# A change to a kernel

A Trainium2 kernel in raw Bass. Each change is traced through the code before it is run; then its result is given, and at the end why.

## The inputs

From the reference program:

~~~python
D_MODEL = 1024
BATCH = 1
SEQ = 256
DEPTH = 2
RET_HEADS = 4
RET_DK = 64
RET_DV = 64
RET_CHUNK = 128
ROPE_BASE = 10000.0
RWKV_HEADS = 6
RWKV_HEAD = 64
RWKV_W = RWKV_HEADS * RWKV_HEAD
DECAY_LORA = 64
AAA_LORA = 64
GATE_LORA = 128
RWKV_GN_EPS = 64e-5
GLA_HEADS = 4
GLA_DK = 48
GLA_DV = 96
GLA_GATE_LORA = 16
GLA_GATE_NORMALIZER = 16.0
GLA_CHUNK = 64
D_MIX = RET_HEADS * RET_DV + RWKV_W + GLA_HEADS * GLA_DV
PEER_HEADS = 8
PEER_NKEYS = 128
PEER_NEXPERTS = PEER_NKEYS * PEER_NKEYS
PEER_QDIM = 256
PEER_QHALF = PEER_QDIM // 2
PEER_TOPK = 16
PEER_BLOCK = 128
NORM_EPS = 1e-6
HEAD_NORM_EPS = 1e-5
RET_SIZES = (RET_HEADS * RET_DK, RET_HEADS * RET_DK, RET_HEADS * RET_DV, RET_HEADS * RET_DV)
RWKV_SIZES = (RWKV_W, RWKV_W, RWKV_W, DECAY_LORA, AAA_LORA, GATE_LORA)
GLA_SIZES = (GLA_HEADS * GLA_DK, GLA_HEADS * GLA_DK, GLA_HEADS * GLA_DV, GLA_GATE_LORA, GLA_HEADS * GLA_DV)
GROUP_SIZES = (sum(RET_SIZES), sum(RWKV_SIZES), sum(GLA_SIZES))
def setup_inputs(seed: int = 0) -> dict:
    key = jax.random.key(seed)
    ks = iter(jax.random.split(key, 32))
    nrm = lambda shape, scale: jax.random.normal(next(ks), shape, jnp.float32) * scale
    L = DEPTH
    return {
        "x": nrm((BATCH, SEQ, D_MODEL), 1.0),
        "norm_mix": 1.0 + nrm((L, D_MODEL), 0.02),
        "norm_ffn": 1.0 + nrm((L, D_MODEL), 0.02),
        "norm_final": 1.0 + nrm((D_MODEL,), 0.02),
        "w_in": nrm((L, D_MODEL, D_IN), D_MODEL ** -0.5),
        "w_out": nrm((L, D_MIX, D_MODEL), D_MIX ** -0.5),
        "rwkv_mu": jax.random.uniform(next(ks), (L, sum(RWKV_SIZES)), jnp.float32),
        "rwkv_w_up": nrm((L, DECAY_LORA, RWKV_W), 0.5 * DECAY_LORA ** -0.5),
        "rwkv_w_bias": jax.random.uniform(next(ks), (L, RWKV_W), jnp.float32, -6.0, 1.0),
        "rwkv_a_up": nrm((L, AAA_LORA, RWKV_W), AAA_LORA ** -0.5),
        "rwkv_a_bias": nrm((L, RWKV_W), 0.5),
        "rwkv_g_up": nrm((L, GATE_LORA, RWKV_W), GATE_LORA ** -0.5),
        "rwkv_k_k": 0.85 + nrm((L, RWKV_W), 0.1),
        "rwkv_k_a": 1.0 + nrm((L, RWKV_W), 0.1),
        "rwkv_r_k": nrm((L, RWKV_HEADS, RWKV_HEAD), 0.1),
        "rwkv_ln_w": 1.0 + nrm((L, RWKV_W), 0.02),
        "rwkv_ln_b": nrm((L, RWKV_W), 0.02),
        "gla_gk_up": nrm((L, GLA_GATE_LORA, GLA_HEADS * GLA_DK), GLA_GATE_LORA ** -0.5),
        "gla_gk_bias": nrm((L, GLA_HEADS * GLA_DK), 0.5),
        "gla_norm_w": 1.0 + nrm((L, GLA_HEADS * GLA_DV), 0.02),
        "peer_w_q": nrm((L, D_MODEL, PEER_HEADS * PEER_QDIM), D_MODEL ** -0.5),
        "peer_sub_keys": nrm((L, PEER_HEADS, 2, PEER_NKEYS, PEER_QHALF), PEER_QHALF ** -0.5),
        "peer_u": nrm((L, PEER_NEXPERTS, D_MODEL), D_MODEL ** -0.5),
        "peer_v": nrm((L, PEER_NEXPERTS, D_MODEL), PEER_TOPK ** -0.5),
    }
def setup_inputs(seed=0):
    import zlib
    import numpy as np
    out = dict(_drawn_inputs(seed))
    spreads = {}
    factors = {'norm_final': 9.046,
     'rwkv_ln_w': 2.903,
     'rwkv_ln_b': 3.049,
     'gla_norm_w': 2.971,
     'norm_ffn': 3.118}
    for name, (base, spread) in spreads.items():
        noise = np.random.default_rng([zlib.crc32(name.encode()), seed]).standard_normal(out[name].shape)
        drawn = base * np.exp(spread * noise) if base else spread * noise
        out[name] = __import__('jax').numpy.asarray(drawn.astype(out[name].dtype))
    for name, factor in factors.items():
        out[name] = (out[name] * factor).astype(out[name].dtype)
    return out
~~~

## The kernel

This version passes the check below. Parts that the changes do not touch are left out, as marked.

~~~python
from contextlib import ExitStack
import numpy as np
import concourse.bass as bass
from concourse import mybir
F32 = mybir.dt.float32
F32R = mybir.dt.float32r
U32 = mybir.dt.uint32
F16 = mybir.dt.float16
I32 = mybir.dt.int32
ALU = mybir.AluOpType
ACT = mybir.ActivationFunctionType
AX = mybir.AxisListType
P = 128
S = 256
NT = S // P
D = 1024
DC = D // P
L = 2
NH = 6
# ... lines 20 to 23 left out
N_IN = 15
N_CH = 8
N_OUT = 4
OUT_CHUNKS = [0, 1, 5, 6, 7, 2, 3, 4]
N_EARLY = 5
PH, TOPK, NKEYS = 8, 16, 128
NEG = -3.0e38
N_BODY, EXP_BODY, FREE, QB = 32, 7, 9, 10
# ... lines 32 to 34 left out
SCRATCH = 75
# ... lines 36 to 46 stand in the diff
NC = sum(CAND_ROWS)
ROW_AT = np.concatenate([[0], np.cumsum(CAND_ROWS)[:-1]])
C_MIX, C_FFN, C_MU, C_WB, C_AB, C_KK, C_KA, C_RK, C_GB = 0, 8, 16, 27, 30, 33, 36, 39, 42
N_COLS = 44
W_WA, W_G, W_GK = 0, 384, 768
N_SMALL = 1024
K_ID, K_IOTA = 0, 128
N_CONST = 256
# ... lines 55 to 64 left out
def trunk(nc, x_in, w_in, w_out, cols, small, rows, norm_final, w_q, keys, u_t, v_t, const, xconst, out):
    with ExitStack() as ctx:
# ... lines 67 to 69 left out
        def sem(name, per_layer=True):
            s = ctx.enter_context(nc.semaphore(name))
            if per_layer:
                layer_sems.append(s)
            return s
        X = sb("x_res", [P, NT, D])
        HT = sb("h_t", [P, DC, S])
        HTH = sb("h_t_hi", [P, DC, S], F32R)
        HTL = sb("h_t_lo", [P, DC, S], F32R)
        RING = sb("w_ring", [P, 2, 2048])
        EH = sb("expert_hi", [P, 4, 512], F32R)
        EL = sb("expert_lo", [P, 4, 512], F32R)
        AH = sb("act_hi", [P, 2, S], F32R)
        AL = sb("act_lo", [P, 2, S], F32R)
        KONST = sb("const_sb", [P, N_CONST])
        ROWC = sb("row_consts", [P, 2, TOPK])
        COLS = sb("cols_sb", [P, N_COLS])
# ... lines 87 to 90 left out
        HOTX = sb("hot_extra", [P, 1024])
        STAT = sb("stat", [P, 96])
        BIGW = 128 * S
        BIG = sb("big", [P, BIGW])
        PS = ctx.enter_context(nc.psum_tensor("ps", [P, 8, 512], F32))
        ident = KONST[:, K_ID:K_ID + 128]
        iota = KONST[:, K_IOTA:K_IOTA + 128]
        used = [0]
        def big(n):
            a = used[0]
            used[0] += n
            assert used[0] <= BIGW, used[0]
            return BIG[:, a:a + n]
        XC = big(N_XCONST)
        HN = big(NT * D).rearrange("p (t d) -> p t d", t=NT)
# ... lines 106 to 143 left out
        RSQ = HOTX[:, 0:512].rearrange("p (t n) -> p t n", t=NT)
        GSQ = GX.rearrange("p s b n -> p (s b n)")[:, 0:768].rearrange("p (t n) -> p t n", t=NT)
        XB = TT.rearrange("p u n -> p (u n)")[:, 0:768].rearrange("p (k n) -> p k n", k=NT)
# ... lines 147 to 154 stand in the diff
        assert used[0] % S == 0
        STAGE1 = used[0] // S
        VAL = big(32 * 16).rearrange("p (u n) -> p u n", u=32)
# ... lines 158 to 162 left out
        ht_flat = HT[:, :, :].rearrange("p c n -> p (c n)")
        TOPV, POS, PICK, GATE, I1F, I2F, PICKI, COLN = (ht_flat[:, 256 * i:256 * (i + 1)].rearrange("p (u n) -> p u n", u=16) for i in range(8))
        ACTS = BIG[:, :].rearrange("p (e t) -> p e t", t=S)
# ... lines 166 to 183 stand in the diff
        cum_ready, exp_ready = sem("cum_ready"), sem("exp_ready")
# ... lines 185 to 205 left out
        rwkv_affine = sem("rwkv_affine")
# ... lines 207 to 215 stand in the diff
        uring = [sem("u0_landed"), sem("u1_landed")]
        u_lo_pool = sem("u_lo_pool")
        u_hi, u_lo, u_done, u_act = sem("u_hi"), sem("u_lo"), sem("u_done"), sem("u_act")
        stage1_done, ones_ready, u_mul = sem("stage1_done"), sem("ones_ready"), sem("u_mul")
# ... lines 220 to 226 stand in the diff
            return w_lo, 4 * i + m + 1
# ... lines 228 to 240 stand in the diff
            if m in D_MANY:
                return u_lo, 2 * (FREE - 1) + 6 * (j - FREE) + D_MANY.index(m) + 1
            return u_lo_pool, 8 + 6 * (FREE - 1) + 2 * (j - FREE) + P_FEW.index(m) + 1
        block = ctx.enter_context(nc.Block())
        early = layer_sems[:layer_sems.index(sc_out) + 1]
        @block.sync
# ... lines 247 to 269 stand in the diff
                        sp.wait_ge(*u_lows_made(4 * i + 2, j - 1, few))
                        sp.wait_ge(*u_lows_made(4 * i + 3, j - 1, few))
                        sp.dma_start(RING[:, i, :], u_t[l, 2 * j + i]).then_inc(uring[i], 16)
                for i in range(2):
                    sp.wait_ge(u_lo_pool, 4 * i + 4)
# ... lines 275 to 282 left out
                for i in range(2):
                    sp.wait_ge(*u_lows_made(4 * i + 2, N_BODY - 1, False))
                    sp.wait_ge(*u_lows_made(4 * i + 3, N_BODY - 1, False))
                    sp.dma_start(RING[:, i, :], v_t[l, i]).then_inc(vring[i], 16)
                with sp.Fori(1, 32) as j:
# ... lines 288 to 296 stand in the diff
                        sp.sem_clear(s)
                sp.sem_inc(go, 1)
            sp.dma_start(FROW, norm_final.partition_broadcast(P)).then_inc(final_row, 16)
            for t in range(NT):
                sp.wait_ge(y_ready, t + 1)
                sp.dma_start(out[0, t * P:(t + 1) * P, :], YOUT[:, t, :]).then_inc(stored, 16)
            sp.wait_ge(stored, 16 * NT)
# ... lines 304 to 317 stand in the diff
                    w_lo_m = EL[:, m, :].rearrange("p (c n) -> p c n", c=4)
# ... lines 319 to 324 stand in the diff
                    mm.then_inc(w_done, 1)
            def split_rows(i, bank, half):
                for t in range(NT) if half is None else [half]:
                    o = PS[:, bank, t * 256:(t + 1) * 256]
                    for m in range(4):
                        pe.wait_ge(*lows_made(i, m))
                        w_hi_m = EH[:, m, :].rearrange("p (c n) -> p c n", c=2)
                        w_lo_m = EL[:, m, :].rearrange("p (c n) -> p c n", c=2)
                        for c in range(2):
                            d = 2 * m + c
                            h_hi, h_lo = HTH[:, d, t * P:(t + 1) * P], HTL[:, d, t * P:(t + 1) * P]
                            pe.matmul(o, h_hi, w_hi_m[:, c, :], start=d == 0, stop=False)
                            pe.matmul(o, h_hi, w_lo_m[:, c, :], start=False, stop=False)
                            mm = pe.matmul(o, h_lo, w_hi_m[:, c, :], start=False, stop=d == DC - 1)
                        if t == NT - 1:
                            mm.then_inc(w_done, 1)
# ... lines 341 to 362 stand in the diff
                for c in range(CT):
# ... lines 364 to 558 left out
            def out_product(i, t, f):
                n = N_IN + i // 2
                pe.wait_ge(ring_landed[n % 2], 16 * (n // 2))
                w = RING[:, n % 2, :].rearrange("p (c n) -> p c n", c=2)
                return pe.matmul(PS[:, 4 + 2 * t + f, :], OT[:, i, t * P:(t + 1) * P], w[:, i % 2, f * 512:(f + 1) * 512],
                                 start=i == 0, stop=i == DC - 1, skip_group_check=True)
            def out_group_used(g):
                pe.wait_ge(res_done, g + 1)
                pe.sem_inc(ring_free, 1)
            def project_out():
                pe.wait_ge(chunk_o_out, 2)
                for i in range(N_EARLY):
# ... lines 571 to 573 left out
                    if i in (1, 3):
                        mm.then_inc(res_done, 1)
                        out_group_used(i // 2)
# ... lines 577 to 616 stand in the diff
                            pe.wait_ge(sc_out, m + 1)
# ... lines 618 to 624 stand in the diff
                pe.wait_ge(sel_ready, 1)
                for i, src in enumerate((I1F, I2F, GATE)):
# ... lines 627 to 629 left out
            def u_half(m, j, few):
# ... lines 631 to 644 left out
                w_hi = EH[:, m % 4, :].rearrange("p (c n) -> p c n", c=4)
                w_lo = EL[:, m % 4, :].rearrange("p (c n) -> p c n", c=4)
# ... lines 647 to 666 left out
            def v_half(m, j, first):
                e, f = m // 2, m % 2
                pe.wait_ge(v_lo, 8 * j + m + 1)
                pe.wait_ge(a_lo, 4 * j + e + 1)
                for t in range(NT):
                    o = PS[:, 2 * t + f, :]
                    a_hi_t, a_lo_t = AH[:, e % 2, t * P:(t + 1) * P], AL[:, e % 2, t * P:(t + 1) * P]
                    start = first and e == 0
                    pe.matmul(o, a_hi_t, EH[:, m % 4, :], start=start, stop=False, skip_group_check=True)
# ... lines 676 to 685 stand in the diff
                group(4)
# ... lines 687 to 729 left out
                group(14)
                units()
# ... lines 732 to 738 stand in the diff
                pe.sem_inc(passed, 1)
                with pe.Fori(1, FREE) as j:
# ... lines 741 to 747 left out
                with pe.Fori(QB, N_BODY - 1) as j:
                    u_and_quads(j, (1, 4, 6))
# ... lines 750 to 761 stand in the diff
            def link(ins):
# ... lines 763 to 794 stand in the diff
# ... lines 795 to 802 left out
                elif g < 12:
                    ins = act.copy(ZRET[:, :, (g - 8) * 256:(g - 7) * 256], ps)
# ... lines 805 to 815 stand in the diff
                if first and m < 4:
                    act.wait_ge(w_done, 4 * len(SPLIT) - 3 + m)
                else:
                    act.wait_ge(u_done, 8 * j + m - 3)
                act.copy(EH[:, m % 4, :], RING[:, m // 4, (m % 4) * 512:(m % 4 + 1) * 512]).then_inc(u_hi, 1)
# ... lines 821 to 884 left out
            def a_split(e, j, first):
# ... lines 886 to 888 left out
                else:
                    if first and e == 2:
                        act.wait_ge(u_mul, 2 + 128 - LATE)
                    act.wait_ge(v_done, 8 * j + 2 * e - 2)
# ... lines 893 to 907 stand in the diff
                        act.activation(SIGA[:, c, 0, :], PS[:, 4 + c // 2, o], ACT.Sigmoid, bias=COLS[:, C_WB + c:C_WB + c + 1]).then_inc(sig_ready, 1)
                        act.activation(SIGA[:, c, 1, :], PS[:, 6 + c // 2, o], ACT.Sigmoid, bias=COLS[:, C_AB + c:C_AB + c + 1]).then_inc(sig_ready, 1)
# ... lines 910 to 1007 left out
                for t in range(NT):
                    act.wait_ge(ot_done, t + 1)
                    act.copy(OT[:, 0:4, t * P:(t + 1) * P], PS[:, 2 * t, :].rearrange("p (c n) -> p c n", c=4))
                    act.copy(OT[:, 4, t * P:(t + 1) * P], PS[:, 2 * t + 1, 0:P]).then_inc(ot_out, 1)
                act.wait_ge(var_ready, 1)
                act.activation(STAT[:, 44:56], STAT[:, 32:44], ACT.Sqrt).then_inc(sd_ready, 1)
                for t in range(NT):
# ... lines 1015 to 1033 stand in the diff
                            u_split(m, 0, True)
                    for m in range(4):
                        act.wait_ge(sc_done, 4 * t + m + 1)
                        act.copy(SC[:, 16 * t + 4 * m:16 * t + 4 * m + 4, :], PS[:, 4 + m, :].rearrange("p (b n) -> p b n", b=4)).then_inc(sc_out, 1)
                u_body(0)
                act.sem_inc(passed, 1)
                with act.Fori(1, EXP_BODY) as j:
                    u_body(j)
# ... lines 1042 to 1058 left out
                for i in range(3):
                    act.wait_ge(sel_done, i + 1)
                    src = PS[:, i, 0:S]
# ... lines 1062 to 1077 left out
                u_and_gates(N_BODY - 1, 0, True)
                for m in range(4, 8):
# ... lines 1080 to 1085 stand in the diff
                            a_split(m // 2, j, False)
# ... lines 1087 to 1098 stand in the diff
            for t in range(NT):
                dve.wait_ge(x_landed[t], 16)
            steps = [0]
            def link(ins):
# ... lines 1103 to 1131 stand in the diff
                link(dve.tensor_tensor(TMP[:, 0:2, :], r[:, :, 0:256], r[:, :, 1:257], ALU.subtract))
# ... lines 1133 to 1140 left out
            def col(n, c):
# ... lines 1142 to 1461 left out
            def u_and_gated(j, quads, next_quads, last):
# ... lines 1463 to 1490 left out
                u_muls(2, j, q + quads)
# ... lines 1492 to 1556 stand in the diff
                gates()
# ... lines 1558 to 1577 left out
                with dve.Fori(1, 32) as j:
                    for m in range(8):
# ... lines 1580 to 1597 stand in the diff
            def u_lows(m, j):
                pool.wait_ge(u_hi, 8 * j + m + 1)
                pool.tensor_tensor(EL[:, m % 4, :], RING[:, m // 4, (m % 4) * 512:(m % 4 + 1) * 512], EH[:, m % 4, :].bitcast(F32), ALU.subtract).then_inc(u_lo_pool, 1)
            steps = [0]
            def link(ins):
                steps[0] += 1
                ins.then_inc(pool_step, 1)
                pool.wait_ge(pool_step, steps[0])
# ... lines 1606 to 1621 left out
            def finish_heads(dst, heads, w, at, gate):
# ... lines 1623 to 1625 left out
                link(pool.tensor_tensor(dst, dst, gate, ALU.mult))
            for i in range(TOPK):
# ... lines 1628 to 1633 stand in the diff
                pool.wait_ge(proj_out, 8)
# ... lines 1635 to 1669 left out
                with pool.Fori(QB, N_BODY) as j:
# ... lines 1671 to 1677 stand in the diff
    const[:, K_IOTA:K_IOTA + P] = np.arange(P)
# ... lines 1679 to 1701 left out
def lay_out(a):
# ... lines 1703 to 1717 left out
    w_in = chunked(np.concatenate([*rw, gkd, np.zeros((L, D, 112), f), head_pad(w[:, :, g0:g0 + 192]), head_pad(w[:, :, g0 + 192:g0 + 384]),
                                   w[:, :, 0:1024], w[:, :, g0 + 384:g0 + 768], w[:, :, g0 + 784:g0 + 1168]], -1))
    w_out = a["w_out"].reshape(L, DC, P, D)[:, OUT_CHUNKS].reshape(L, N_OUT, 2, P, D)
    w_out = np.ascontiguousarray(w_out.transpose(0, 1, 3, 2, 4)).reshape(L, N_OUT, P, 2 * D)
# ... lines 1722 to 1734 left out
    keys = np.ascontiguousarray(a["peer_sub_keys"].reshape(L, 16, P, P).transpose(0, 3, 1, 2)).reshape(L, P, 2048)
# ... lines 1736 to 1751 left out
~~~

## The check

Each version is built for the chip and then run in the instruction-level simulator with its race detector on. The run must end, and the outputs must be finite and agree with the reference within bounds. A version can fail by a data race, a semaphore race, a deadlock, NaN or inf, wrong values, a read of memory that it has not written, or a refusal by the build. The simulator fills memory that was never written with NaN and refuses most reads of bytes that still belong to an earlier tile. The race detector takes semaphore waits and drains, with what follows from them, as order. Queue order serves between TensorE's matmuls and transposes, except in the row-tile case below; on another engine it does not order a compute instruction's write after an earlier compute instruction's read, whatever the distance. It also counts as data races, when nothing orders them, two engines on one PSUM bank and 32-partition quadrant, reads included; two matmuls from different row tiles of one tiling mode into one bank and quadrant; and two Pool instructions in which different Q7 cores both read or both write the same 16 partitions, the cores being counted from each operand's start partition. A wait on an engine's compute instruction covers its earlier compute instructions. Most reads of SBUF or PSUM bytes last written under another tensor's name are refused, padding included.

## Change 1, to the kernel above

~~~diff
--- before.py
+++ after.py
@@ -36,11 +36,9 @@
 GATE_SCALE = 2.0 ** 15
 D_FEW, P_MANY = (2, 6), (0, 1, 3, 4, 5, 7)
 D_MANY, P_FEW = (0, 1, 2, 4, 5, 6), (3, 7)
-KEY_LOAD = N_IN + N_OUT
-N_RING = KEY_LOAD + 1 + PH
-IN_SPLIT, Q_SPLIT = range(1, N_IN), range(1, PH)
-SPLIT = [*IN_SPLIT, *(KEY_LOAD + 1 + g for g in Q_SPLIT)]
-WHOLE = [n for n in range(N_RING) if n not in SPLIT and n != KEY_LOAD]
+Q_LOAD = N_IN + N_OUT
+N_RING = Q_LOAD + PH
+SPLIT = [*range(N_IN), *range(Q_LOAD, N_RING)]
 LOG_DECAY_SCALE = -float(np.exp(-0.5))
 NORM_EPS, HEAD_EPS, GN_EPS = 1e-6, 1e-5, 64e-5
 CAND_ROWS = [TOPK // (i + 1) for i in range(TOPK)]
@@ -147,8 +145,7 @@
         OT = HT
         used[0] = 0
         QT = big(16 * S).rearrange("p (b n) -> p b n", b=16)
-        HNF = big(NT * D).rearrange("p (t d) -> p t d", t=NT)
-        KEYS = big(16 * P).rearrange("p (b n) -> p b n", b=16)
+        KEYS = BIG[:, 4096:6144]
         used[0] = SCRATCH * S
         SC = big(NT * 2048).rearrange("p (u n) -> p u n", u=32)
         SC2 = big(2048).rearrange("p (u n) -> p u n", u=16)
@@ -166,18 +163,20 @@
         HOT = [v.bitcast(F16).rearrange("p (m n) -> p m n", m=16) for v in (ht_flat[:, 0:1024], ht_flat[:, 1024:2048], HOTX[:, :])]
         GATEH = HOTX[:, 0:128].bitcast(F16)
         DECODE = PS[:, 0:4, :].rearrange("p b n -> p (b n)").rearrange("p (m u n) -> p m u n", m=8, u=16)
+        DIAG = HOTX[:, 768:1024].rearrange("p (t n) -> p t n", t=NT)
+        SQUARES = [HN, BIG[:, 0:NT * D].rearrange("p (t d) -> p t d", t=NT)]
         FROW = BIG[:, 0:D]
         YOUT = BIG[:, D:D + NT * D].rearrange("p (t d) -> p t d", t=NT)
         const_landed = sem("const_landed", False)
         rows_made = sem("rows_made", False)
         x_landed = [sem("x0_landed", False), sem("x1_landed", False)]
         go = sem("layer_go", False)
-        first_landed = sem("first_landed", False)
+        first_landed, second_landed = sem("first_landed", False), sem("second_landed", False)
         params_landed, ring0_landed, ring1_landed = sem("params_landed"), sem("ring0_landed"), sem("ring1_landed")
-        ring_free, keys_copied = sem("ring_free"), sem("keys_copied")
+        ring_free, keys_landed = sem("ring_free"), sem("keys_landed")
         sumsq_ready, rms_ready, rstd_ready, rstd_turned = sem("sumsq_ready"), sem("rms_ready"), sem("rstd_ready"), sem("rstd_turned")
-        h_ready, h_turned, ht_ready = sem("h_ready"), sem("h_turned"), sem("ht_ready")
-        proj_done, proj_out = sem("proj_done"), sem("proj_out")
+        diag_ready, h_turned, h_hi, h_lo = sem("diag_ready"), sem("h_turned"), sem("h_hi"), sem("h_lo")
+        proj_out = sem("proj_out")
         mixed = sem("mixed")
         zeros_ready = sem("zeros_ready")
         tanh_ready, lora_done, sig_ready = sem("tanh_ready"), sem("lora_done"), sem("sig_ready")
@@ -207,9 +206,8 @@
         mix_ready, rwkv_ready = sem("mix_ready"), sem("rwkv_ready")
         ot_done, ot_out = sem("ot_done"), sem("ot_out")
         res_done, res_out = sem("res_done"), sem("res_out")
-        split_ready = sem("split_ready")
         w_hi, w_lo, w_done = sem("w_hi"), sem("w_lo"), sem("w_done")
-        q_done, q_out, sc_done, sc_out = sem("q_done"), sem("q_out"), sem("sc_done"), sem("sc_out")
+        q_out, sc_done, sc_out = sem("q_out"), sem("sc_done"), sem("sc_out")
         passed, arrived = sem("passed"), sem("layer_arrived")
         dve_step, act_step, pool_step = sem("dve_step"), sem("act_step"), sem("pool_step")
         gdiff_ready, gexp_ready, sel_ready, sel_done, sel_out = sem("gdiff_ready"), sem("gexp_ready"), sem("sel_ready"), sem("sel_done"), sem("sel_out")
@@ -220,7 +218,7 @@
         hot_eq, hot_gate, quad_done, quad_out = (sem(n) for n in ("hot_eq", "hot_gate", "quad_done", "quad_out"))
         vring = [sem("v0_landed"), sem("v1_landed")]
         v_hi, v_lo, a_hi, a_lo, v_done = sem("v_hi"), sem("v_lo"), sem("a_hi"), sem("a_lo"), sem("v_done")
-        peer_out = sem("peer_out")
+        v_top, peer_out = sem("v_top"), sem("peer_out")
         final_row, y_ready, stored = sem("final_row", False), sem("y_ready", False), sem("stored", False)
         ring_landed = [ring0_landed, ring1_landed]
         def lows_made(i, m):
@@ -228,13 +226,9 @@
         def freed(n):
             if n in SPLIT:
                 return lows_made(SPLIT.index(n), 3)
-            if n == KEY_LOAD:
-                return keys_copied, 1
-            return ring_free, WHOLE.index(n) + 1
-        def in_group_done(g):
-            return (w_done, 4 * SPLIT.index(g) + 4) if g in IN_SPLIT else (proj_done, WHOLE.index(g) + 1)
-        def q_group_done(g):
-            return (w_done, 4 * SPLIT.index(KEY_LOAD + 1 + g) + 4) if g in Q_SPLIT else (q_done, 1)
+            return ring_free, n - N_IN + 1
+        def group_done(n):
+            return w_done, 4 * SPLIT.index(n) + 4
         def u_lows_made(m, j, few):
             if few:
                 return (u_lo, 2 * (j - 1) + D_FEW.index(m) + 1) if m in D_FEW else (u_lo_pool, 8 + 6 * (j - 1) + P_MANY.index(m) + 1)
@@ -247,23 +241,30 @@
         def _(sp):
             def first_loads(l):
                 sp.dma_start(COLS[:, :], cols[l]).then_inc(first_landed, 16)
-                for i in range(2):
-                    sp.dma_start(RING[:, i, :], w_in[l, i]).then_inc(first_landed, 16)
+                sp.dma_start(RING[:, 0, :], w_in[l, 0]).then_inc(first_landed, 16)
+            def second_load(l):
+                sp.dma_start(RING[:, 1, :], w_in[l, 1]).then_inc(second_landed, 16)
             for t in range(NT):
                 sp.dma_start(X[:, t, :], x_in[0, t * P:(t + 1) * P, :]).then_inc(x_landed[t], 16)
             sp.dma_start(KONST[:, :], const).then_inc(const_landed, 16)
             first_loads(0)
+            second_load(0)
+            sp.sem_inc(go, 1)
             with sp.Fori(0, L) as l:
                 sp.dma_start(XC, xconst).then_inc(params_landed, 16)
                 sp.dma_start(SM, small[l]).then_inc(params_landed, 16)
                 sp.dma_start(ROWS, rows[l].partition_broadcast(P)).then_inc(params_landed, 16)
-                src = ([w_in[l, g] for g in range(N_IN)] + [w_out[l, g] for g in range(N_OUT)] + [keys[l]]
+                src = ([w_in[l, g] for g in range(N_IN)] + [w_out[l, g] for g in range(N_OUT)]
                        + [w_q[l, g] for g in range(PH)])
                 for n in range(2, N_RING):
+                    if n == Q_LOAD:
+                        sp.wait_ge(ot_done, 2 * NT)
+                        sp.dma_start(KEYS, keys[l]).then_inc(keys_landed, 16)
                     sp.wait_ge(*freed(n - 2))
                     sp.dma_start(RING[:, n % 2, :], src[n]).then_inc(ring_landed[n % 2], 16)
-                for i in range(2):
-                    sp.wait_ge(*freed(N_RING - 2 + i))
+                for n in (N_RING - 2, N_RING - 1):
+                    i = n % 2
+                    sp.wait_ge(*freed(n))
                     sp.dma_start(RING[:, i, :], u_t[l, i]).then_inc(uring[i], 16)
                 def next_u(j, few):
                     for i in range(2):
@@ -288,9 +289,10 @@
                     for i in range(2):
                         sp.wait_ge(v_lo, 8 * j + 4 * i - 4)
                         sp.dma_start(RING[:, i, :], v_t[l, 2 * j + i]).then_inc(vring[i], 16)
-                for i in range(2):
-                    sp.wait_ge(v_lo, 252 + 4 * i)
+                sp.wait_ge(v_lo, 252)
                 first_loads(L - 1)
+                sp.wait_ge(v_lo, 256)
+                second_load(L - 1)
                 sp.wait_ge(arrived, 4)
                 for s in layer_sems:
                     if s not in early:
@@ -304,14 +306,15 @@
         @block.tensor
         def _(pe):
             pe.wait_ge(const_landed, 16)
-            def turn_h(src, k):
-                for t in range(NT):
-                    pe.wait_ge(h_ready, NT * k + t + 1)
+            def turn_h(k):
+                for t in range(NT):
+                    pe.wait_ge(diag_ready, NT * k + t + 1)
                     for c in range(DC):
-                        mm = pe.transpose(PS[:, 2 * t + c // 4, (c % 4) * P:(c % 4 + 1) * P], src[:, t, c * P:(c + 1) * P], ident)
-                        if c % 4 == 3:
+                        mm = pe.matmul(PS[:, 4 + c // 2, c % 2 * S + t * P:c % 2 * S + (t + 1) * P], X[:, t, c * P:(c + 1) * P], DIAG[:, t, :],
+                                       start=True, stop=True)
+                        if t == NT - 1 and c % 2 == 1:
                             mm.then_inc(h_turned, 1)
-            def split_products(i, bank):
+            def split_products(i, bank, k=None):
                 for m in range(4):
                     pe.wait_ge(*lows_made(i, m))
                     w_hi_m = EH[:, m, :].rearrange("p (c n) -> p c n", c=4)
@@ -319,6 +322,8 @@
                     o = PS[:, bank, m // 2 * 256:(m // 2 + 1) * 256]
                     for c in range(4):
                         d = 4 * (m % 2) + c
+                        if k is not None and m < 2:
+                            pe.wait_ge(h_lo, DC * k + d + 1)
                         pe.matmul(o, w_hi_m[:, c, :], HTH[:, d, :], start=d == 0, stop=False)
                         pe.matmul(o, w_hi_m[:, c, :], HTL[:, d, :], start=False, stop=False)
                         mm = pe.matmul(o, w_lo_m[:, c, :], HTH[:, d, :], start=False, stop=d == DC - 1)
@@ -341,22 +346,10 @@
             def group(g, half=None):
                 if g >= 4 and half != 1:
                     pe.wait_ge(proj_out, g - 3)
-                if g in IN_SPLIT:
-                    if g == IN_SPLIT[0]:
-                        pe.wait_ge(split_ready, 2)
-                    if g < N_CH:
-                        split_products(SPLIT.index(g), g % 4)
-                    else:
-                        split_rows(SPLIT.index(g), g % 4, half)
-                    return
-                pe.wait_ge(ht_ready, 4)
-                w = RING[:, g % 2, :].rearrange("p (b c n) -> p b c n", b=2, c=DC)
-                for b in range(2):
-                    for c in range(DC):
-                        mm = pe.matmul(PS[:, g % 4, b * 256:(b + 1) * 256], w[:, b, c, :], HT[:, c, :], start=c == 0, stop=c == DC - 1)
-                mm.then_inc(proj_done, 1)
-                pe.wait_ge(proj_done, 1)
-                pe.sem_inc(ring_free, 1)
+                if g < N_CH:
+                    split_products(g, g % 4, 0 if g == 0 else None)
+                else:
+                    split_rows(g, g % 4, half)
             def lora():
                 pe.wait_ge(params_landed, 48)
                 pe.wait_ge(tanh_ready, 1)
@@ -577,40 +570,22 @@
                 pe.wait_ge(rwkv_ready, 1)
                 turn_out(N_EARLY, DC)
                 pe.wait_ge(ot_out, 4)
-                for i in range(N_EARLY, DC):
-                    for t in range(NT):
-                        for f in range(2):
-                            mm = out_product(i, t, f)
-                        if i == DC - 1:
-                            mm.then_inc(res_done, 1)
-                    if i == 5:
-                        mm.then_inc(res_done, 1)
-                        out_group_used(2)
-                pe.wait_ge(res_done, 5)
-                pe.sem_inc(ring_free, 1)
+                for t in range(NT):
+                    for f in range(2):
+                        mm = out_product(5, t, f)
+                mm.then_inc(res_done, 1)
+                out_group_used(2)
+                for t in range(NT):
+                    for f in range(2):
+                        out_product(6, t, f)
+                        out_product(7, t, f).then_inc(res_done, 1)
+                out_group_used(6)
             def queries():
-                kn = N_IN + N_OUT
                 for g in range(PH):
-                    n = kn + 1 + g
-                    if g == 0:
-                        pe.wait_ge(ht_ready, 8)
-                        pe.wait_ge(res_out, 4)
                     if g >= 4:
                         pe.wait_ge(q_out, g - 3)
-                    if g in Q_SPLIT:
-                        if g == Q_SPLIT[0]:
-                            pe.wait_ge(split_ready, 4)
-                        split_products(SPLIT.index(n), g % 4)
-                        continue
-                    pe.wait_ge(ring_landed[n % 2], 16 * (n // 2))
-                    w = RING[:, n % 2, :].rearrange("p (b c n) -> p b c n", b=2, c=DC)
-                    for b in range(2):
-                        for c in range(DC):
-                            mm = pe.matmul(PS[:, g % 4, b * 256:(b + 1) * 256], w[:, b, c, :], HT[:, c, :],
-                                           start=c == 0, stop=c == DC - 1)
-                    mm.then_inc(q_done, 1)
-                    pe.wait_ge(q_done, 1)
-                    pe.sem_inc(ring_free, 1)
+                    split_products(N_IN + g, g % 4, 1 if g == 0 else None)
+                pe.wait_ge(keys_landed, 16)
                 for t in range(NT):
                     for m in range(4):
                         if t:
@@ -618,7 +593,7 @@
                         pe.wait_ge(q_out, 2 * m + 2 if t == 0 else PH)
                         for i in range(4):
                             b = 4 * m + i
-                            mm = pe.matmul(PS[:, 4 + m, i * P:(i + 1) * P], QT[:, b, t * P:(t + 1) * P], KEYS[:, b, :],
+                            mm = pe.matmul(PS[:, 4 + m, i * P:(i + 1) * P], QT[:, b, t * P:(t + 1) * P], KEYS[:, b * P:(b + 1) * P],
                                            start=True, stop=True)
                         mm.then_inc(sc_done, 1)
             def turn_sel():
@@ -676,10 +651,26 @@
                     pe.matmul(o, a_hi_t, EL[:, m % 4, :], start=False, stop=False, skip_group_check=True)
                     mm = pe.matmul(o, a_lo_t, EH[:, m % 4, :], start=False, stop=True, skip_group_check=True)
                 mm.then_inc(v_done, 1)
+            def v_ending():
+                for t in range(NT):
+                    for m in range(4, 8):
+                        e, f = m // 2, m % 2
+                        pe.wait_ge(v_lo, 248 + m + 1)
+                        pe.wait_ge(a_lo, 4 * (N_BODY - 1) + e + 1)
+                        o = PS[:, 2 * t + f, :]
+                        a_hi_t, a_lo_t = AH[:, e % 2, t * P:(t + 1) * P], AL[:, e % 2, t * P:(t + 1) * P]
+                        pe.matmul(o, a_hi_t, EH[:, m % 4, :], start=False, stop=False, skip_group_check=True)
+                        pe.matmul(o, a_hi_t, EL[:, m % 4, :], start=False, stop=False, skip_group_check=True)
+                        mm = pe.matmul(o, a_lo_t, EH[:, m % 4, :], start=False, stop=True, skip_group_check=True)
+                        if t == NT - 1:
+                            mm.then_inc(v_done, 1)
+                        elif m >= 6:
+                            mm.then_inc(v_top, 1)
             with pe.Fori(0, L) as l:
-                turn_h(HN, 0)
-                pe.wait_ge(first_landed, 48 * l + 48)
-                for g in range(3):
+                turn_h(0)
+                group(0)
+                pe.wait_ge(go, l + 1)
+                for g in range(1, 3):
                     group(g)
                 lora()
                 group(3)
@@ -732,7 +723,7 @@
                 invert()
                 chunks()
                 project_out()
-                turn_h(HNF, 1)
+                turn_h(1)
                 queries()
                 for m in range(8):
                     u_half(m, None, True)
@@ -750,12 +741,14 @@
                 u_and_quads(N_BODY - 1, (1,))
                 for m in range(8):
                     v_half(m, 0, True)
-                with pe.Fori(1, 32) as j:
+                with pe.Fori(1, N_BODY - 1) as j:
                     for m in range(8):
                         v_half(m, j, False)
+                for m in range(4):
+                    v_half(m, N_BODY - 1, False)
+                v_ending()
                 pe.wait_ge(v_done, 256)
                 pe.sem_inc(arrived, 1)
-                pe.wait_ge(go, l + 1)
         @block.scalar
         def _(act):
             steps = [0]
@@ -763,32 +756,39 @@
                 steps[0] += 1
                 ins.then_inc(act_step, 1)
                 act.wait_ge(act_step, steps[0])
-            def sumsq_tile(k, dst, t):
-                act.activation(dst[:, t, :], X[:, t, :], ACT.Square, accum_out=STAT[:, 4 * k + t:4 * k + t + 1]).then_inc(sumsq_ready, 1)
-            def root(k):
-                act.wait_ge(rms_ready, k + 1)
-                act.activation(STAT[:, 4 * k + 2:4 * k + 4], STAT[:, 4 * k:4 * k + 2], ACT.Sqrt).then_inc(rstd_ready, 1)
-            def evac_h(col, k):
+            def squares(k, t, f):
+                a = 8 * k + 2 * t + f
+                act.activation(SQUARES[k][:, t, f * 512:(f + 1) * 512], X[:, t, f * 512:(f + 1) * 512], ACT.Square, accum_out=STAT[:, a:a + 1]).then_inc(sumsq_ready, 1)
+            def root(k, t):
+                a = 8 * k + 4 + t
+                act.wait_ge(rms_ready, NT * k + t + 1)
+                act.activation(STAT[:, a:a + 1], STAT[:, a:a + 1], ACT.Sqrt, scale=1.0 / D).then_inc(rstd_ready, 1)
+            def root_table():
+                act.activation(STAT[:, 62:63], KONST[:, 0:1], ACT.Sqrt)
+            def h_split(col, k):
                 for c in range(DC):
-                    if c % 4 == 0:
-                        act.wait_ge(h_turned, 4 * k + c // 4 + 1)
-                    ins = act.activation(HT[:, c, 0:P], PS[:, c // 4, (c % 4) * P:(c % 4 + 1) * P], ACT.Identity, scale=COLS[:, col + c:col + c + 1])
-                    if c % 4 == 3:
-                        ins.then_inc(ht_ready, 1)
-            def w_split(i):
+                    if c % 2 == 0:
+                        act.wait_ge(h_turned, 4 * k + c // 2 + 1)
+                    act.activation(HTH[:, c, :], PS[:, 4 + c // 2, c % 2 * S:(c % 2 + 1) * S], ACT.Identity, scale=COLS[:, col + c:col + c + 1]).then_inc(h_hi, 1)
+            def landed(i):
                 n = SPLIT[i]
                 if n == 1:
-                    act.wait_ge(first_landed, 48 * l + 48)
+                    act.wait_ge(second_landed, 16 * l + 16)
                 else:
                     act.wait_ge(ring_landed[n % 2], 16 * (n // 2))
+            def w_high(i, m):
+                act.wait_ge(w_done, 4 * i - 3 + m)
+                act.copy(EH[:, m, :], RING[:, SPLIT[i] % 2, m * 512:(m + 1) * 512]).then_inc(w_hi, 1)
+            def w_split(i):
+                landed(i)
                 for m in range(4):
-                    if i:
-                        act.wait_ge(w_done, 4 * i - 3 + m)
-                    act.copy(EH[:, m, :], RING[:, n % 2, m * 512:(m + 1) * 512]).then_inc(w_hi, 1)
+                    w_high(i, m)
+            def first_split(m):
+                act.copy(EH[:, m, :], RING[:, 0, m * 512:(m + 1) * 512]).then_inc(w_hi, 1)
             def w_split_in(g):
-                w_split(SPLIT.index(g))
+                w_split(g)
             def evac_group(g):
-                act.wait_ge(*in_group_done(g))
+                act.wait_ge(*group_done(g))
                 ps = PS[:, g % 4, :].rearrange("p (b n) -> p b n", b=2)
                 if g < 6:
                     if g == 0:
@@ -805,11 +805,6 @@
                 else:
                     ins = act.copy(ZGLA[:, :, (g - 12) * 256:(g - 11) * 256], ps)
                 ins.then_inc(proj_out, 1)
-            def keys_out():
-                n = N_IN + N_OUT
-                act.wait_ge(ring_landed[n % 2], 16 * (n // 2))
-                link(act.copy(KEYS, RING[:, n % 2, :].rearrange("p (b n) -> p b n", b=16)))
-                act.sem_inc(keys_copied, 1)
             def u_split(m, j, first):
                 if m % 4 == 0:
                     act.wait_ge(uring[m // 4], 16 * (j + 1))
@@ -893,15 +888,18 @@
                 act.copy(AH[:, e % 2, :], ACTS[:, 4 * j + e, :]).then_inc(a_hi, 1)
             for t in range(NT):
                 act.wait_ge(x_landed[t], 16)
-                sumsq_tile(0, HN, t)
-            root(0)
+                for f in range(2):
+                    squares(0, t, f)
+                root(0, t)
+            act.wait_ge(first_landed, 32)
+            for m in range(4):
+                first_split(m)
             with act.Fori(0, L) as l:
                 steps[0] = 0
-                act.wait_ge(first_landed, 48 * l + 48)
-                evac_h(C_MIX, 0)
-                w_split(0)
-                act.wait_ge(ht_ready, 4)
-                act.copy(HTH[:, :, :], HT[:, :, :]).then_inc(split_ready, 1)
+                act.wait_ge(first_landed, 32 * l + 32)
+                h_split(C_MIX, 0)
+                w_split_in(1)
+                act.wait_ge(go, l + 1)
                 def gates_of_decay():
                     for c in range(CT):
                         o = slice(c % 2 * 256, c % 2 * 256 + 256)
@@ -1015,19 +1013,21 @@
                     act.wait_ge(ot_done, NT + t + 1)
                     act.copy(OT[:, N_EARLY:DC, t * P:(t + 1) * P], PS[:, 2 * t, 0:384].rearrange("p (c n) -> p c n", c=3)).then_inc(ot_out, 1)
                 for t in range(NT):
-                    act.wait_ge(res_out, 2 * t + 2)
-                    sumsq_tile(1, HNF, t)
-                root(1)
-                keys_out()
-                evac_h(C_FFN, 1)
-                act.wait_ge(ht_ready, 8)
-                act.copy(HTH[:, :, :], HT[:, :, :]).then_inc(split_ready, 1)
-                w_split(len(IN_SPLIT))
+                    for f in range(2):
+                        act.wait_ge(res_out, 2 * t + f + 1)
+                        squares(1, t, f)
+                    root(1, t)
+                    if t == 0:
+                        landed(N_IN)
+                    for m in range(2 * t, 2 * t + 2):
+                        w_high(N_IN, m)
+                h_split(C_FFN, 1)
+                w_split(N_IN + 1)
                 for g in range(PH):
-                    act.wait_ge(*q_group_done(g))
+                    act.wait_ge(*group_done(Q_LOAD + g))
                     act.copy(QT[:, 2 * g:2 * g + 2, :], PS[:, g % 4, :].rearrange("p (b n) -> p b n", b=2)).then_inc(q_out, 1)
                     if g + 2 < PH:
-                        w_split(len(IN_SPLIT) + g + 1)
+                        w_split(N_IN + g + 2)
                 for t in range(NT):
                     if t == NT - 1:
                         for m in range(4):
@@ -1080,6 +1080,7 @@
                     if m % 2 == 0:
                         a_split(m // 2, 0, True)
                     v_split(m, 0, True)
+                root_table()
                 with act.Fori(1, 32) as j:
                     for m in range(8):
                         if m % 2 == 0:
@@ -1087,12 +1088,16 @@
                         v_split(m, j, False)
                 act.wait_ge(v_hi, 256)
                 for t in range(NT):
-                    act.wait_ge(peer_out, 3 + t)
-                    if t == NT - 1:
-                        act.sem_inc(arrived, 1)
-                    sumsq_tile(0, HN, t)
-                root(0)
-                act.wait_ge(go, l + 1)
+                    for f in range(2):
+                        act.wait_ge(peer_out, 2 * t + f + 1)
+                        squares(0, t, f)
+                    root(0, t)
+                    if t == 0:
+                        act.wait_ge(first_landed, 64)
+                    for m in range(2 * t, 2 * t + 2):
+                        act.wait_ge(v_done, 256 - 3 + m)
+                        first_split(m)
+                act.sem_inc(arrived, 1)
         @block.vector
         def _(dve):
             dve.wait_ge(const_landed, 16)
@@ -1103,29 +1108,26 @@
                 steps[0] += 1
                 ins.then_inc(dve_step, 1)
                 dve.wait_ge(dve_step, steps[0])
-            def norm_rows(k, dst):
-                dve.wait_ge(sumsq_ready, NT * (k + 1))
-                a = 4 * k
-                dve.tensor_scalar(STAT[:, a:a + 2], STAT[:, a:a + 2], 1.0 / D, NORM_EPS, ALU.mult, ALU.add).then_inc(rms_ready, 1)
-                dve.wait_ge(rstd_ready, k + 1)
-                dve.reciprocal(STAT[:, a:a + 2], STAT[:, a + 2:a + 4]).then_inc(rstd_turned, 1)
-                dve.wait_ge(rstd_turned, k + 1)
-                for t in range(NT):
-                    dve.tensor_scalar(dst[:, t, :], X[:, t, :], STAT[:, a + t:a + t + 1], None, ALU.mult).then_inc(h_ready, 1)
-            def evac_h(col, k):
+            def scaled_diagonal(k, t):
+                a = 8 * k + 2 * t
+                m = 8 * k + 4 + t
+                dve.wait_ge(sumsq_ready, 4 * k + 2 * t + 2)
+                dve.tensor_scalar(STAT[:, m:m + 1], STAT[:, a:a + 1], STAT[:, a + 1:a + 2], NORM_EPS * D, ALU.add, ALU.add).then_inc(rms_ready, 1)
+                dve.wait_ge(rstd_ready, NT * k + t + 1)
+                dve.reciprocal(STAT[:, m + 2:m + 3], STAT[:, m:m + 1]).then_inc(rstd_turned, 1)
+                dve.wait_ge(rstd_turned, NT * k + t + 1)
+                dve.tensor_scalar(DIAG[:, t, :], ident, STAT[:, m + 2:m + 3], None, ALU.mult).then_inc(diag_ready, 1)
+            def h_lows(col, k):
                 for c in range(DC):
-                    if c % 4 == 0:
-                        dve.wait_ge(h_turned, 4 * k + 3 + c // 4)
-                    ins = dve.tensor_scalar(HT[:, c, P:S], PS[:, 2 + c // 4, (c % 4) * P:(c % 4 + 1) * P], COLS[:, col + c:col + c + 1], None, ALU.mult)
-                    if c % 4 == 3:
-                        ins.then_inc(ht_ready, 1)
-            def h_lows(n):
-                dve.wait_ge(split_ready, n)
-                dve.tensor_tensor(HTL[:, :, :], HT[:, :, :], HTH[:, :, :].bitcast(F32), ALU.subtract).then_inc(split_ready, 1)
+                    dve.wait_ge(h_hi, DC * k + 2 * (c // 2) + 2)
+                    dve.scalar_tensor_tensor(HTL[:, c, :], PS[:, 4 + c // 2, c % 2 * S:(c % 2 + 1) * S], COLS[:, col + c:col + c + 1],
+                                             HTH[:, c, :].bitcast(F32), ALU.mult, ALU.subtract).then_inc(h_lo, 1)
+            def w_low(i, m):
+                dve.wait_ge(w_hi, 4 * i + m + 1)
+                dve.tensor_tensor(EL[:, m, :], RING[:, SPLIT[i] % 2, m * 512:(m + 1) * 512], EH[:, m, :].bitcast(F32), ALU.subtract).then_inc(w_lo, 1)
             def w_lows(i):
                 for m in range(4):
-                    dve.wait_ge(w_hi, 4 * i + m + 1)
-                    dve.tensor_tensor(EL[:, m, :], RING[:, SPLIT[i] % 2, m * 512:(m + 1) * 512], EH[:, m, :].bitcast(F32), ALU.subtract).then_inc(w_lo, 1)
+                    w_low(i, m)
             def mix(g):
                 dve.wait_ge(proj_out, g + 1)
                 r = RAW[:, g % 2, :, :]
@@ -1492,65 +1494,71 @@
                 if last:
                     v_lows(3, 0)
                 u_muls(3, j, q + quads)
-            norm_rows(0, HN)
+            for t in range(NT):
+                scaled_diagonal(0, t)
+            w_lows(0)
             dve.wait_ge(rows_made, 2 * TOPK)
             with dve.Fori(0, L) as l:
                 steps[0] = 0
-                dve.wait_ge(first_landed, 48 * l + 48)
-                evac_h(C_MIX, 0)
-                h_lows(1)
+                dve.wait_ge(first_landed, 32 * l + 32)
+                h_lows(C_MIX, 0)
+                w_lows(1)
+                dve.wait_ge(go, l + 1)
                 for g in range(4):
-                    w_lows(g)
+                    if g:
+                        w_lows(g + 1)
                     mix(g)
                 scans()
-                w_lows(4)
+                w_lows(5)
                 mix(4)
                 kk_max()
                 keys_scaled()
-                w_lows(5)
+                w_lows(6)
                 kk_turned()
                 mix(5)
                 bonus()
-                w_lows(6)
+                w_lows(7)
                 gla_biases()
                 kk_units()
                 rows_of_a()
-                w_lows(7)
+                w_lows(8)
                 gla_gates()
                 columns_of_b()
-                w_lows(8)
+                w_lows(9)
                 dve.wait_ge(gacc_zero, 1)
                 level(0, 4)
-                w_lows(9)
+                w_lows(10)
                 rotate()
                 level(1, 4)
                 level(2, 4)
                 decayed(0, 6)
-                w_lows(10)
+                w_lows(11)
                 level(3, 6)
                 decayed(1, 4)
-                w_lows(11)
+                w_lows(12)
                 level(4, 6)
                 level(5, 4)
-                w_lows(12)
+                w_lows(13)
                 level(6, 4)
                 level(7, 6)
-                w_lows(13)
+                w_lows(14)
                 level(8, 4)
                 rwkv_units()
                 rwkv_chunks()
                 rwkv_out()
                 dve.sem_inc(rwkv_ready, 1)
                 for t in range(NT):
-                    dve.wait_ge(res_done, N_OUT + t)
                     for f in range(2):
+                        dve.wait_ge(res_done, 4 + 2 * t + f)
                         xs = X[:, t, f * 512:(f + 1) * 512]
                         dve.tensor_tensor(xs, xs, PS[:, 4 + 2 * t + f, :], ALU.add).then_inc(res_out, 1)
-                dve.wait_ge(res_out, 4)
-                norm_rows(1, HNF)
-                evac_h(C_FFN, 1)
-                h_lows(3)
-                for i in range(len(IN_SPLIT), len(SPLIT)):
+                        if t == 1:
+                            w_low(N_IN, f)
+                    scaled_diagonal(1, t)
+                for m in range(2, 4):
+                    w_low(N_IN, m)
+                h_lows(C_FFN, 1)
+                for i in range(N_IN + 1, len(SPLIT)):
                     w_lows(i)
                 topk()
                 dve.sem_inc(passed, 1)
@@ -1580,18 +1588,23 @@
                         if m % 2 == 0:
                             a_lows(m // 2, j)
                         v_lows(m, j)
-                for f in range(2):
-                    dve.wait_ge(v_done, 255 + f)
-                    for t in range(NT):
+                for t in range(NT):
+                    for f in range(2):
+                        if t == 0:
+                            dve.wait_ge(v_top, f + 1)
+                        else:
+                            dve.wait_ge(v_done, 256 - 1 + f)
                         xs = X[:, t, f * 512:(f + 1) * 512]
                         dve.tensor_tensor(xs, xs, PS[:, 2 * t + f, :], ALU.add).then_inc(peer_out, 1)
-                dve.wait_ge(peer_out, 4)
+                        if t == 1:
+                            w_low(0, f)
+                    scaled_diagonal(0, t)
+                for m in range(2, 4):
+                    w_low(0, m)
                 dve.sem_inc(arrived, 1)
-                norm_rows(0, HN)
-                dve.wait_ge(go, l + 1)
             dve.wait_ge(final_row, 16)
             for t in range(NT):
-                dve.scalar_tensor_tensor(YOUT[:, t, :], X[:, t, :], STAT[:, t:t + 1], FROW, ALU.mult, ALU.mult).then_inc(y_ready, 1)
+                dve.scalar_tensor_tensor(YOUT[:, t, :], X[:, t, :], STAT[:, 6 + t:7 + t], FROW, ALU.mult, ALU.mult).then_inc(y_ready, 1)
         @block.gpsimd
         def _(pool):
             pool.wait_ge(const_landed, 16)
@@ -1628,6 +1641,7 @@
                 pool.memset(ROWC[:, 0, i:i + 1], float(ROW_AT[i])).then_inc(rows_made, 1)
                 pool.memset(ROWC[:, 1, i:i + 1], float(CAND_ROWS[i - 1] if i else 0)).then_inc(rows_made, 1)
             with pool.Fori(0, L) as l:
+                pool.wait_ge(go, l + 1)
                 pool.memset(RAW[:, :, :, 0:1], 0.0).then_inc(zeros_ready, 1)
                 steps[0] = 0
                 pool.wait_ge(gcum_ready, 1)
@@ -1671,7 +1685,6 @@
                     for m in P_FEW:
                         u_lows(m, j)
                 pool.sem_inc(arrived, 1)
-                pool.wait_ge(go, l + 1)
 def constants():
     const = np.zeros((P, N_CONST), np.float32)
     const[:, K_ID:K_ID + P] = np.eye(P)
~~~

### Trace

1. The diff, hunk by hunk.
- Constants: `Q_LOAD`, `N_RING` = 27, `SPLIT` has 23 entries.
- Buffers: `KEYS` moves to `BIG[:, 4096:6144]`; `HNF` goes; `DIAG` is `HOTX[:, 768:1024]`; `SQUARES` are scratch in `BIG`.
- Semaphores: new `second_landed`, `keys_landed`, `diag_ready`, `h_hi`, `h_lo`, `v_top`; `h_ready`, `ht_ready`, `split_ready`, `proj_done`, `q_done` go.
- sync: ring halves 0 and 1 load separately, `go` starts at 1, keys arrive by DMA.
- tensor: `turn_h` becomes X times a diagonal into banks 4 to 7; `project_out` reorders its last chunks; `queries` loses its waits; `v_ending` is added; the `go` wait moves.
- scalar: half-row squares, per-tile roots, `h_split`, `first_split` at the layer end.
- vector: `scaled_diagonal`, `h_lows`, `w_low`, new residual loops.
- gpsimd: the `go` wait moves to the loop start.

2. Ring counts. `ring_free` is raised by `out_group_used(0)`, `(1)`, `(2)` and `(6)`: 4 in all. `freed(15..18)` asks for 1 to 4. Loads 19 to 26 are SPLIT indices 15 to 22, and `lows_made` asks for up to 4*22+4 = 92. `w_low` runs 23 indices of 4, also 92. The last `freed` loop of sync uses n = 25 and 26 with i = 1 and 0, which matches the ring halves. The counts agree.

3. The norm. Tile t of k writes partial sums to STAT columns 8k+2t and 8k+2t+1. `scaled_diagonal` adds both plus NORM_EPS*D into 8k+4+t, the root scales by 1/D, and the reciprocal lands in 8k+6+t. For k=0 that gives columns 6 and 7, which the final store reads as `STAT[:, 6 + t:7 + t]`. The `sumsq_ready` waits are 2, 4, 6, 8 against 4 increments per k. The arithmetic is sound. Both matmul operands, X and `DIAG`, are F32 in SBUF, and the output is `X.T @ diag`, the turned scaled rows.

4. Does each `start=True` in `turn_h` spoil its neighbours in the bank? Four outputs of 128 columns share one bank. The Trainium skill's PSUM page says a first matmul clears bits over the bank, not data, and every output here is a single matmul. The other values remain.

5. `turn_h(1)` now targets `PS[:, 4 + c // 2, ...]`, so c=0,1 go to bank 4, c=2,3 to 5, c=4,5 to 6 and c=6,7 to 7, for each t. Who else holds those banks? `out_product` writes `PS[:, 4 + 2 * t + f, :]`: t=0 uses banks 4 and 5, t=1 uses 6 and 7. The vector engine drains them with `dve.tensor_tensor(xs, xs, PS[:, 4 + 2 * t + f, :], ALU.add)`.

6. Running this for layer 0. `res_done` counts 1, 2, 3 for the groups, then 4 and 5 for t=0 (f=0, 1), then 6 and 7 for t=1. Vector waits 4, reads bank 4; waits 5, reads bank 5. It then runs `scaled_diagonal(1, 0)`, which raises `diag_ready` from 2 to 3. Only afterwards does it go to t=1: wait 6, read bank 6, wait 7, read bank 7.
Tensor finishes the products with `out_group_used(6)`, whose wait is `res_done >= 7`, its own work. It goes on to `turn_h(1)`, t=0: `pe.wait_ge(diag_ready, 3)`. That is met as soon as tile 0's diagonal exists. It writes banks 4 and 5, then with c=4 bank 6 and with c=6 bank 7.

7. Can an unseen chain order the bank 6 read before that write? Vector reads bank 6 after its own instruction that raised `diag_ready` to 3, so that value cannot cover it. The removed `queries` wait was `pe.wait_ge(res_out, 4)`, and it stood after the turning anyway. No `res_out` wait is printed between the end of `project_out` and `turn_h(1)`; the end of `project_out`, the whole of `turn_h` and the call in the main loop are all printed. Queue order on tensor says nothing about vector. The write to banks 6 and 7 and vector's read are therefore unordered. The contents at stake are tile 1's unread output products, so an overwrite would also corrupt X. The four quadrants are all touched, so it is a bank conflict besides.

8. The layer start with k=0. `turn_h(0)` at layer 1 follows `pe.wait_ge(v_done, 256)`, and the v products sit in banks 0 to 3. Vector's t=1 residual reads banks 2 and 3 while tensor turns tile 0 into banks 4 to 7. Those are disjoint. `group(0)` writes bank 0 after `h_lo`, which vector raises only after its residual. The same scheme is clean here because the banks differ.

9. `v_ending`. For t=0, m=6 and 7 raise `v_top` to 1 and 2, and vector reads banks 0 and 1. Tensor is then on banks 2 and 3. For t=1, `v_done` goes 253 to 256 and vector waits 255 and 256. Act's `first_split(m)` waits 253+m, matching each EH slot's last use. This closes.

10. Layer end loads. Sync runs `first_loads(L - 1)` in both layers, giving `first_landed` 32, 64, 96. Act waits `act.wait_ge(first_landed, 64)` at the end of each trip. In layer 0 this covers the load. In layer 1 the value is already 64, while a third load writes `RING[:, 0, :]` after `v_lo` 252. `first_split` reads `RING[:, 0, ...]` with only `v_done` and old values behind it, and vector's `w_low(0, m)` reads the same bytes. Nothing waits for 96 there, so this is a second unordered pair, later in the run.

11. Clears and `go`. `go` is 1 before the loop and 2 after layer 0. Before its `go` wait, tensor touches `diag_ready`, `h_turned`, `w_lo`, `h_lo` and `w_done`, all early semaphores that the end clear skips. `v_top` and `peer_out` have been observed before `arrived` reaches 4. No cycle appears. The keys DMA waits `ot_done` 4, whose overlap with left-out buffers cannot be fully seen.

12. Weighing. Step 6 gives a tensor write into banks 6 and 7 with no order against vector's reads, in layer 0, on every run. Step 10 gives a DMA write unordered with ring reads in layer 1. Wrong values could follow the first, but the unordered access is what would be met first. The forecast is a data race at the second norm's turning.

Verdict before the run: it fails with a data race (chance of passing: 3 in 100).

### Result

The version failed with a data race.

~~~text
PsumBankConflict: PSUM bank conflict (core 0): PE WRITE(ps) and the earlier DVE READ(ps) both use PSUM bank 6, partitions 0-31, and nothing orders them: the earlier instruction is DVE instruction #262 and engine PE is only synchronized with DVE instructions through #261.
Prior Instruction I-5391 : DVE TensorTensor wait:S[res_done]>=6 out=[dt.float32@x_res_set+1024:[[2048, 128], [1, 512]]] in=[dt.float32@x_res_set+1024:[[2048, 128], [1, 512]], dt.float32@ps_set+3072:[[4096, 128], [1, 512]]] op=AluOpType.add  update:S[res_out]++1
Current Instruction I-2357 :  PE Matmult out=[dt.float32@ps_set+3072:[[4096, 128], [1, 128]]] in=[dt.float32@hot_extra_set+768:[[1024, 128], [1, 128]], dt.float32@x_res_set+512:[[2048, 128], [1, 128]]] start_tensor_calc=True stop_tensor_calc=True tile_size=(128, 128) tile_position=(0, 0) 
~~~

## Trying a fix

Step 6 names this race: DVE #262, waiting `res_done` 6, reads bank 6 at ps offset 3072. PE knows only #261 through `diag_ready` 3 when `turn_h(1)` writes it from X offset 512, c=4. Banks 6 and 7 need `res_out` 3 and 4. Step 10's stale `first_landed` 64 needs 96 in layer 1.

~~~diff
--- before.py
+++ after.py
@@ -311,4 +311,6 @@
                     pe.wait_ge(diag_ready, NT * k + t + 1)
                     for c in range(DC):
+                        if k == 1 and t == 0 and c in (4, 6):
+                            pe.wait_ge(res_out, c // 2 + 1)
                         mm = pe.matmul(PS[:, 4 + c // 2, c % 2 * S + t * P:c % 2 * S + (t + 1) * P], X[:, t, c * P:(c + 1) * P], DIAG[:, t, :],
                                        start=True, stop=True)
@@ -1094,5 +1096,5 @@
                     root(0, t)
                     if t == 0:
-                        act.wait_ge(first_landed, 64)
+                        act.wait_ge(first_landed, 32 * l + 64)
                     for m in range(2 * t, 2 * t + 2):
                         act.wait_ge(v_done, 256 - 3 + m)
~~~

Waits of 3 and 4 on `res_out` put vector's reads of banks 6 and 7 before the turning. Those reads need only `res_done` 6 and 7, already raised, so no cycle arises. `first_landed` reaches 64 and 96, matching 32 * l + 64; vector inherits that through `w_hi`. The loads need only `v_lo` 252. The main risk is an overlap of `DIAG`, `KEYS` or the squares scratch with buffers used in left-out lines, which the first fault may have hidden. Chance of passing: 77 in 100.

The patched version passed the check.

The run confirms that the patch cures the bank 6 fault; it was not run on a chip. It gives up part of an overlap: tile 0's columns from c=4 on now wait for tile 1's residual. "Those reads need only `res_done` 6 and 7" is false: `w_low(N_IN, 0)` stands before the bank 7 read and waits for `w_hi` 61, which needs no turning. The `first_landed` line was not tested alone.

## Why change 1 failed

The rule is the check's: two engines on one PSUM bank and quadrant need an order between them. Before the change, `norm_rows(1, HNF)` followed `dve.wait_ge(res_out, 4)`, and `turn_h` used banks 0 to 3.

The fault can show on a chip: the Trainium skill's PSUM page says that such a pair, when its accesses overlap in time, raises a collision error and mostly gives the reader wrong data. Unread products could also be overwritten.

The trace in hindsight. The forecast was right. Steps 6 and 7 decided it.

Step 1 says that `queries` loses its waits; it keeps those on `q_out` and gains one on `keys_landed`, which does not touch the forecast. Step 9 has one false statement: "Tensor is then on banks 2 and 3". At `v_top` 1, after m=6, TensorE still has m=7 to write into bank 1 while vector reads bank 0. The banks still differ, so the conclusion stands.

Step 10's second fault was never reported, but the code supports it: on a semaphore that is not cleared between trips, a wait for a fixed count that an earlier trip has already met does not order this trip's load. The patched version waits `32 * l + 64`, so it lacks this fault. Step 11 left the keys overlap open on left-out buffers; the patched version keeps that DMA as it was and passes.

To carry over. When a per-tile handshake replaces a whole-phase wait, list the PSUM banks and quadrants the consumer writes after the first tile's signal, and check that each access to them that another engine may still have to make is ordered against those writes.
